# A change to a kernel

A Trainium2 kernel in Tile. Each change is traced through the code before it is run; then its result is given, and at the end why.

## The inputs

From the reference program:

~~~python
D_MODEL = 1024
BATCH = 1
SEQ = 512
DEPTH = 1
GM_GROUPS = 4
GM_DIM = 128
GM_WIDTH = GM_GROUPS * GM_DIM
GM_CHUNK = 128
GDN_HEADS = 4
GDN_DK = 128
GDN_DV = 128
GDN_QK_WIDTH = GDN_HEADS * GDN_DK
GDN_V_WIDTH = GDN_HEADS * GDN_DV
GDN_CONV = 4
GDN_CHUNK = 64
D_MIX = GM_WIDTH + GDN_V_WIDTH
IN_SPLITS = (GM_WIDTH, 2 * GM_WIDTH, 2 * GM_WIDTH + GDN_QK_WIDTH, 2 * GM_WIDTH + 2 * GDN_QK_WIDTH, 2 * GM_WIDTH + 2 * GDN_QK_WIDTH + GDN_V_WIDTH, 2 * GM_WIDTH + 2 * GDN_QK_WIDTH + 2 * GDN_V_WIDTH, 2 * GM_WIDTH + 2 * GDN_QK_WIDTH + 2 * GDN_V_WIDTH + GDN_HEADS)
IN_COLS = IN_SPLITS[-1] + GDN_HEADS
N_EXPERTS = 32
TOP_K = 4
D_FF = D_MODEL
SWIGLU_LIMIT = 7.0
SWIGLU_ALPHA = 1.702
MOE_BLOCK = 256
N_MOD = 6
EPS = 1e-6
kernel_name = 'hybrid_gmlp_gdn_moe_adaln'
_drawn_inputs = setup_inputs
def setup_inputs(seed: int = 0) -> dict:
    key = jax.random.key(seed)
    ks = jax.random.split(key, 24)
    L, D = DEPTH, D_MODEL
    def nrm(k, shape, s):
        return s * jax.random.normal(k, shape, jnp.float32)
    return {
        'x': nrm(ks[0], (BATCH, SEQ, D), 1.0),
        'c': nrm(ks[1], (BATCH, D), 1.0),
        'w_ada': nrm(ks[2], (L, D, N_MOD * D), 0.5 * D ** -0.5),
        'b_ada': nrm(ks[3], (L, N_MOD * D), 0.02),
        'norm1_w': 1.0 + nrm(ks[4], (L, D), 0.05),
        'w_in': nrm(ks[5], (L, D, IN_COLS), D ** -0.5),
        'gm_vnorm_w': 1.0 + nrm(ks[6], (L, GM_GROUPS, GM_DIM), 0.05),
        'gm_w_spatial': nrm(ks[7], (L, GM_GROUPS, GM_CHUNK, GM_CHUNK), GM_CHUNK ** -0.5),
        'gm_b_spatial': 1.0 + nrm(ks[8], (L, GM_GROUPS, GM_CHUNK), 0.1),
        'gdn_conv_w': nrm(ks[9], (L, GDN_CONV, 2 * GDN_QK_WIDTH + GDN_V_WIDTH), GDN_CONV ** -0.5),
        'gdn_a_log': jnp.log(jax.random.uniform(ks[10], (L, GDN_HEADS), jnp.float32, 1.0, 16.0)),
        'gdn_dt_bias': jnp.log(jnp.expm1(jax.random.uniform(ks[11], (L, GDN_HEADS), jnp.float32, 1e-3, 1e-1))),
        'gdn_onorm_w': 1.0 + nrm(ks[12], (L, GDN_DV), 0.05),
        'w_out': nrm(ks[13], (L, D_MIX, D), D_MIX ** -0.5),
        'norm2_w': 1.0 + nrm(ks[14], (L, D), 0.05),
        'w_router': nrm(ks[15], (L, D, N_EXPERTS), D ** -0.5),
        'b_router': nrm(ks[16], (L, N_EXPERTS), 0.01),
        'w_gu': nrm(ks[17], (L, N_EXPERTS, D, 2 * D_FF), D ** -0.5),
        'b_gu': nrm(ks[18], (L, N_EXPERTS, 2 * D_FF), 0.02),
        'w_down': nrm(ks[19], (L, N_EXPERTS, D_FF, D), D_FF ** -0.5),
        'b_down': nrm(ks[20], (L, N_EXPERTS, D), 0.02),
        'norm_f_w': 1.0 + nrm(ks[21], (D,), 0.05),
    }
def setup_inputs(seed=0):
    import zlib
    import numpy as np
    out = dict(_drawn_inputs(seed))
    spreads = {}
    factors = {'norm1_w': 2.702,
     'gm_vnorm_w': 6.891,
     'gm_b_spatial': 2.859,
     'gdn_dt_bias': 3.218,
     'gdn_onorm_w': 5.553,
     'b_router': 36.959,
     'b_gu': 47.136,
     'b_down': 56.497,
     'norm2_w': 6.921}
    for name, (base, spread) in spreads.items():
        noise = np.random.default_rng([zlib.crc32(name.encode()), seed]).standard_normal(out[name].shape)
        drawn = base * np.exp(spread * noise) if base else spread * noise
        out[name] = jnp.asarray(drawn.astype(out[name].dtype))
    for name, factor in factors.items():
        out[name] = (out[name] * factor).astype(out[name].dtype)
    return out
~~~

## The kernel

This version passes the check below. Parts that the changes do not touch are left out, as marked.

~~~python
from contextlib import ExitStack
import concourse.bass as bass
import concourse.tile as tile
from concourse import mybir
F32 = mybir.dt.float32
F32R = mybir.dt.float32r
BF16 = mybir.dt.bfloat16
I32 = mybir.dt.int32
U32 = mybir.dt.uint32
AF = mybir.ActivationFunctionType
OP = mybir.AluOpType
AX = mybir.AxisListType
PSUM = bass.MemoryType.PSUM
DRAM = bass.MemoryType.DRAM
P = 128
SEQ = 512
D = 1024
KC = D // P
NT = SEQ // P
NE = 32
TOPK = 4
EPS = 1e-6
NEG = -1e30
COL_U, COL_GV, COL_Q, COL_K, COL_V, COL_Z, COL_AB = 0, 512, 1024, 1536, 2048, 2560, 3072
N_CHUNK = 8
CH = 64
CAP = 512
UNIT = 64
N_RING = 13
N_W = 4
N_STAGE = 2
N_MS = 3
N_EARLY = 8
# ... lines 34 to 40 stand in the diff
                 gdn_conv_w, gdn_a_log, gdn_dt_bias, gdn_onorm_w, w_out, norm2_w, w_router,
                 b_router, w_gu, b_gu, w_down, b_down, norm_f_w, out, dbg=None, n_exp=NE):
    nc = tc.nc
    V, S, G, T = nc.vector, nc.scalar, nc.gpsimd, nc.tensor
    top = ExitStack()
    const = top.enter_context(tc.tile_pool(name="const", bufs=1, side="left"))
    r0 = top.enter_context(tc.tile_pool(name="r0", bufs=1, side="left"))
    ry = ExitStack()
    yp = ry.enter_context(tc.tile_pool(name="yp", bufs=1, side="right"))
    pps = ExitStack()
    psB = pps.enter_context(tc.tile_pool(name="psB", bufs=8, space=PSUM))
    def show(name, t):
        if dbg is not None and name in dbg:
            nc.gpsimd.dma_start(dbg[name], t)
    def mm(o, l, r, start=True, stop=True):
        T.matmul(o, l, r, start=start, stop=stop, skip_group_check=True)
    def bank(shape=None):
        return psB.tile(shape or [P, 512], F32, name="bank", tag="bank")
    def rsqrt(dst, src, pool):
        shp = [P, src.free_size()]
        a = pool.tile(shp, F32, name=f"rs{shp[1]}", bufs=2)
        y = pool.tile(shp, F32, name=f"ry{shp[1]}", bufs=2)
        V.tensor_scalar(a.bitcast(I32), src.bitcast(I32), 1, None, op0=OP.logical_shift_right)
        V.tensor_scalar(y.bitcast(I32), a.bitcast(I32), -1.0, 1597463007.0, op0=OP.mult, op1=OP.add)
        for i in range(3):
            V.scalar_tensor_tensor(a, y, -0.5, y, op0=OP.mult, op1=OP.mult)
            V.tensor_tensor(a, a, src, op=OP.mult)
            V.scalar_tensor_tensor(dst if i == 2 else y, a, 1.5, y, op0=OP.add, op1=OP.mult)
    pro = ExitStack()
    pp = pro.enter_context(tc.tile_pool(name="pro", bufs=1, side="right", reuse_waits="tile"))
    pre = ExitStack()
    pq = pre.enter_context(tc.tile_pool(name="pre", bufs=1, side="right"))
# ... lines 73 to 80 left out
    xts = [pq.tile([P, D], F32, name=f"x{t}") for t in range(NT)]
# ... lines 82 to 92 left out
    G.iota(jp, pattern=[[1, P]], base=0, channel_multiplier=-1)
    ident = const.tile([P, P], F32, name="ident")
    V.tensor_scalar(ident, jp, 0.0, None, op0=OP.is_equal)
# ... lines 96 to 99 left out
    T.transpose(cols_ps, vt, ident[0:125, 0:125])
# ... lines 101 to 107 left out
    def load_half(src, i, mul=None):
        nk = src.shape[0] // P // 2
        w = pp.tile([P, 1024], F32, name="w", bufs=N_STAGE)
        w3 = w.rearrange("p (k c) -> p k c", k=nk)
        nc.sync.dma_start(w3, src[i * nk * P:(i + 1) * nk * P, :].rearrange("(k p) c -> p k c", p=P))
        if mul is not None:
            G.tensor_tensor(w3, w3, mul, op=OP.mult)
        hi = pp.tile([P, 1024], F32R, name="whi", bufs=N_W)
        lo = pp.tile([P, 1024], F32R, name="wlo", bufs=N_W)
        S.activation(hi, w, AF.Copy)
        G.tensor_tensor(lo, w, hi.bitcast(F32), op=OP.subtract)
# ... lines 119 to 130 left out
    def ahead(n):
        while len(ready) < min(n_used[0] + n, len(order)):
            src, i = order[len(ready)]
            f = len(ready) - n_in
            g1f = (f // 2) % 2
            ready.append(load_half(src, i, g1row[:, None, g1f * 512:(g1f + 1) * 512].to_broadcast([P, 2, 512])
# ... lines 137 to 141 left out
    def proj_half(ps, w, i, j):
        hi, lo = w
        js = slice(j * P, (j + 1) * P)
        n = 0
        for a, b in ((hi, hhi), (lo, hhi), (hi, hlo)):
            for k in range(4):
                mm(ps, a[:, k, js], b[:, i * 4 + k, :], start=i == 0 and n == 0, stop=i == 1 and n == 11)
                n += 1
    hT = r0.tile([P, KC, SEQ], F32, name="hT", tag="f16")
    ss = pq.tile([P, NT], F32, name="ss")
    sq = pq.tile([P, D], F32, name="sq")
    for t in range(NT):
        S.activation(sq, xts[t], AF.Square, accum_out=ss[:, t:t + 1])
    V.tensor_scalar(ss, ss, 1.0 / D, EPS, op0=OP.mult, op1=OP.add)
    rsqrt(ss, ss, pq)
    for t in range(NT):
        V.tensor_scalar(xts[t], xts[t], ss[:, t:t + 1], None, op0=OP.mult)
    for kk in range(2):
        for t in range(NT):
            ps = bank([P, 4, P])
            for j in range(4):
                k = kk * 4 + j
                T.transpose(ps[:, j, :], xts[t][:, k * P:(k + 1) * P], ident)
            S.activation(hT[:, kk * 4:kk * 4 + 4, t * P:(t + 1) * P], ps, AF.Copy)
    sel2 = const.tile([P, 2], F32, name="sel2")
    V.tensor_tensor(sel2[:, 0:1], ident[:, 0:1], ident[:, 32:33], op=OP.add)
    V.tensor_tensor(sel2[:, 1:2], ident[:, 64:65], ident[:, 96:97], op=OP.add)
    g1row = pp.tile([P, D], F32, name="g1row")
    g2f = r0.tile([P, D], F32, name="g2f")
# ... lines 171 to 174 left out
    def modulate(half):
        mrow = bank()
        for k in range(KC):
            for s_ in range(2):
                g = s_ * 2 + k % 2
                mm(mrow[g * 32:g * 32 + 32, :], c_act[:, k:k + 1].to_broadcast([P, 32]),
# ... lines 181 to 186 left out
        ks = slice(half * 4, half * 4 + 4)
# ... lines 188 to 190 left out
        for k in range(half * 4, half * 4 + 4):
            V.tensor_scalar(hT[:, k, :], hT[:, k, :], s1[:, k:k + 1], sh1[:, k:k + 1],
                            op0=OP.mult, op1=OP.add)
            S.activation(hhi[:, k, :], hT[:, k, :], AF.Copy)
            V.tensor_tensor(hlo[:, k, :], hT[:, k, :], hhi[:, k, :].bitcast(F32), op=OP.subtract)
# ... lines 196 to 198 left out
    fps = [bank() for _ in range(6)]
# ... lines 200 to 207 left out
    gds = ExitStack()
    gd = gds.enter_context(tc.tile_pool(name="gd", bufs=1, side="right", reuse_waits="tile"))
    ivs = ExitStack()
# ... lines 211 to 215 left out
    V.tensor_scalar(tri64, jp64, 0.0, None, op0=OP.is_ge)
    strict64 = gd.tile([P, CH], F32, name="strict64")
    V.tensor_scalar(strict64, jp64, 0.0, None, op0=OP.is_gt)
    id64 = gd.tile([P, CH], F32, name="id64")
    V.tensor_scalar(id64, jp64, 0.0, None, op0=OP.is_equal)
    mneg = gd.tile([P, CH], BF16, name="mneg")
    V.tensor_scalar(mneg, jp64, 0.0, NEG, op0=OP.is_lt, op1=OP.mult)
    ident_b = gd.tile([P, P], BF16, name="ident_b")
    V.tensor_copy(ident_b, ident)
# ... lines 225 to 229 left out
    V.scalar_tensor_tensor(tribd, jp, 0.0, bd1, op0=OP.is_ge, op1=OP.mult)
    ii = gd.tile([P, 32], I32, name="ii")
    G.iota(ii, pattern=[[1, 32]], base=0, channel_multiplier=0)
    pi = gd.tile([P, 32], I32, name="pi")
    G.iota(pi, pattern=[[0, 32]], base=0, channel_multiplier=1)
# ... lines 235 to 238 left out
    V.tensor_tensor(id32, ta[:, 2, :], ii, op=OP.is_equal)
    for n in range(5):
# ... lines 241 to 244 left out
        V.tensor_tensor(tb[:, 0, :], ta[:, 0, :], ta[:, 1, :], op=OP.is_equal)
        V.tensor_scalar(ta[:, 0, :], ta[:, 2, :], n, None, op0=OP.logical_shift_right)
        V.tensor_tensor(tb[:, 1, :], ta[:, 0, :], ta[:, 1, :], op=OP.is_equal)
        V.tensor_tensor(lvl[:, n, :], tb[:, 0, :], tb[:, 1, :], op=OP.subtract)
    V.tensor_scalar(lvl, lvl, 0.0, None, op0=OP.max)
# ... lines 250 to 254 left out
    def conv_silu(ps, blk, dst):
        t = gd.tile([P, SEQ], F32, name="cv", tag="cv", bufs=3)
        S.activation(t, ps, AF.Copy, scale=convc(3, blk))
        for j in (2, 1, 0):
            d = 3 - j
            V.scalar_tensor_tensor(t[:, d:SEQ], ps[:, 0:SEQ - d], convc(j, blk), t[:, d:SEQ],
                                   op0=OP.mult, op1=OP.add)
        S.activation(dst, t.rearrange("p (c i) -> p c i", i=CH), AF.Silu)
    def bc_col(a, n):
        return a[:, :, None].to_broadcast([P, a.shape[1], n])
# ... lines 265 to 267 left out
    S.activation(wab2[:, :, 0:8], wab, AF.Copy)
    V.tensor_tensor(wab2[:, :, 8:16], wab, wab2[:, :, 0:8].bitcast(F32), op=OP.subtract)
    alog = gd.tile([P, 2], F32, name="alog")
    dtb = gd.tile([P, 2], F32, name="dtb")
    for hb in range(2):
        for dst, src in ((alog, gdn_a_log), (dtb, gdn_dt_bias)):
            S.dma_start(dst[hb * 64:hb * 64 + 64, :],
                        bass.AP(tensor=src.tensor, offset=src.offset + hb, ap=[[0, 64], [2, 2]]))
# ... lines 276 to 283 left out
    def gates():
        si = gd.tile([16, 2, 2, 2], I32, name="si")
        G.iota(si, pattern=[[1, 2], [4, 2], [2, 2]], base=0, channel_multiplier=0)
        sp = gd.tile([16, 8], I32, name="sp")
        G.iota(sp, pattern=[[0, 8]], base=0, channel_multiplier=1)
        V.tensor_scalar(sp, sp, 7, None, op0=OP.bitwise_and)
        sab = gd.tile([16, 2, 4], F32, name="sab")
        V.tensor_tensor(sab.rearrange("p a b -> p (a b)"), si.rearrange("p a b c -> p (a b c)"), sp, op=OP.is_equal)
# ... lines 292 to 308 left out
        V.tensor_tensor(ga, ga, dtb[:, None, :].to_broadcast([P, N_CHUNK, 2]), op=OP.add)
        V.scalar_tensor_tensor(tmp(0), ga, -1.0, ga, op0=OP.mult, op1=OP.min)
        S.activation(tmp(1), tmp(0), AF.Exp)
        V.tensor_scalar(tmp(2), tmp(1), 2.0, None, op0=OP.add)
        V.reciprocal(tmp(3), tmp(2))
        V.tensor_tensor(tmp(4), tmp(1), tmp(3), op=OP.mult)
        V.tensor_tensor(tmp(5), tmp(4), tmp(4), op=OP.mult)
# ... lines 316 to 318 left out
        V.scalar_tensor_tensor(tmp(6), tmp(6), 1.0, tmp(4), op0=OP.add, op1=OP.mult)
        V.tensor_scalar(ga, ga, 0.0, None, op0=OP.max)
        V.scalar_tensor_tensor(ga, tmp(6), 2.0, ga, op0=OP.mult, op1=OP.add)
# ... lines 322 to 325 left out
        S.activation(tmp(7), beta, AF.Exp, scale=-1.0)
        V.tensor_scalar(tmp(7), tmp(7), 1.0, None, op0=OP.add)
# ... lines 328 to 346 left out
    V.tensor_scalar(trif, jp, 0.0, None, op0=OP.is_ge)
# ... lines 348 to 354 left out
    def ada_rest():
# ... lines 356 to 364 left out
        for part in range(2, 6):
            if part in (3,):
# ... lines 367 to 383 left out
                dst = sh2 if part == 3 else s2
# ... lines 385 to 405 left out
            if part == 2:
                for half in range(2):
                    fs = slice(half * 512, (half + 1) * 512)
                    ps = bank()
                    mm(ps, ones, acc[:, fs])
                    V.tensor_tensor(g1row[:, fs], g1row[:, fs], ps, op=OP.add)
            elif part == 5:
                for half in range(2):
                    fs = slice(half * 512, (half + 1) * 512)
                    ps = bank()
                    mm(ps, ones, acc[:, fs])
                    V.tensor_tensor(g2f[:, fs], g2f[:, fs], ps, op=OP.add)
            else:
                ps = bank([P, KC])
                for i in range(KC):
                    mm(ps[:, i:i + 1], acc[:, i * P:(i + 1) * P], one_col)
                dst = sh2 if part == 3 else s2
# ... lines 423 to 433 left out
    def proj(use):
        ps = [bank() for _ in range(2)]
# ... lines 436 to 454 left out
    def fill(n):
# ... lines 456 to 485 left out
    V.tensor_tensor(wsT, pw, rep(trif, 4), op=OP.mult)
# ... lines 487 to 492 left out
    V.tensor_tensor(gt, bc_col(gaf, CH), rep(tri64, NC2), op=OP.mult)
# ... lines 494 to 496 left out
        mm(gr, ident_b, rep(mneg, 8), start=True, stop=False)
# ... lines 498 to 519 left out
    V.tensor_tensor(brk, bef, rk, op=OP.mult)
    V.tensor_tensor(b2, brk, rk, op=OP.mult)
    V.tensor_tensor(mt, mt, bc_col(b2, CH), op=OP.mult)
    V.tensor_tensor(rki, ssk[:, 0, :], rk, op=OP.mult)
    V.tensor_tensor(kd, edf, rk, op=OP.mult)
    V.tensor_tensor(bkd, brk, kd, op=OP.mult)
# ... lines 526 to 590 left out
    V.tensor_tensor(xfe, xf, bc_col(egf, CH), op=OP.mult)
    V.tensor_tensor(xfv, xf, bc_col(rki, CH), op=OP.mult)
# ... lines 593 to 610 left out
    G.tensor_tensor(qkt, qkt, bc_col(rk, CH), op=OP.mult)
    ktk = gd.tile([P, NC2, P], F32, name="ktk")
    vtk = gd.tile([P, NC2, P], F32, name="vtk")
    for src, dst in ((kT, ktk), (vT, vtk)):
# ... lines 615 to 629 left out
    xp = top.enter_context(tc.tile_pool(name="xp", bufs=1, side="left", reuse_waits="tile"))
# ... lines 631 to 633 left out
    dp = top.enter_context(tc.tile_pool(name="dp", bufs=1, space=DRAM))
    n_rows = SEQ * TOPK
    y_rows = dp.tile([n_rows + CAP, D], F32, name="y_rows")
# ... lines 637 to 643 left out
    def bias_parts():
        for q in range(6):
            src = b_down[0, :, (q - 4) * 512:(q - 3) * 512] if q > 3 else b_gu[0, :, q * 512:(q + 1) * 512]
# ... lines 647 to 658 left out
    for _ in background:
# ... lines 660 to 674 left out
            u = gd.tile([P, SEQ], F32, name="gu", tag="cv", bufs=3)
# ... lines 676 to 717 left out
    def out_mm(part, w, f, t):
        ts, fs = slice(t * P, (t + 1) * P), slice(f * 512, f * 512 + 512)
        ps = bank()
# ... lines 721 to 752 left out
    rows = [slice(0, 64), slice(64, 128)]
    pairs = [(hb, hp) for hb in range(2) for hp in range(2)]
    on = gd.tile([P, 2, NC2], F32, name="on")
# ... lines 756 to 763 left out
        V.tensor_tensor(on0, on0, on1, op=OP.mult)
# ... lines 765 to 774 left out
    for ch in range(N_CHUNK):
# ... lines 776 to 792 left out
        if ch < N_CHUNK - 1:
            for hb in range(2):
                ps = bank([P, 2, P])
# ... lines 796 to 801 left out
                else:
                    V.tensor_copy(st[:, hb], ps)
        fill(2)
        for hb, hp in pairs:
            mm(po[rows[hb], 1, hp, :], qkt[rows[hb], ch * 2 + hp, :], vn[rows[hb], hp, :])
        if ch:
            for hp in range(2):
                S.activation(oo[:, ch * 2 + hp, :], po[:, 0, hp, :], AF.Copy, scale=eg[:, ch, hp:hp + 1])
# ... lines 810 to 815 left out
        fill(1)
# ... lines 817 to 823 left out
    while fill_from:
        fill(1)
    for f in late:
        f()
    for _ in background:
        pass
    split_yt(2)
    w = [take() for _ in range(4)]
# ... lines 832 to 838 left out
    xhi = r0.tile([P, NT, D], F32R, name="xhi", tag="f16")
    xlo = [None] * NT
    inv = xp.tile([P, NT], F32, name="inv")
    posm = xp.tile([P, NT, NE], F32, name="posm")
    wts = xp.tile([P, NT, TOPK], F32, name="wts")
    lg = xp.tile([P, NT, NE], F32, name="lg")
    chosen = xp.tile([P, NT, NE], F32, name="chosen")
    top1 = xp.tile([P, NT], F32, name="top1")
    slots = xp.tile([P, NT, TOPK], I32, name="slots")
# ... lines 848 to 854 left out
    moe = ExitStack()
    moe_sb = ExitStack()
# ... lines 857 to 859 left out
    def load_chunk(i):
        p, j = divmod(i, 12)
        if p >= n_exp:
            return
        t = ring[i % N_RING]
        e = bass.ds(ids[p], 1) if p else slice(0, 1)
# ... lines 866 to 871 left out
    op = ExitStack()
    ow = op.enter_context(tc.tile_pool(name="ow", bufs=1, side="left", reuse_waits="tile"))
    iota_i = ow.tile([P, P], I32, name="iota_i")
    G.iota(iota_i, pattern=[[1, P]], base=0, channel_multiplier=0)
    iota = xp.tile([P, P], F32, name="iota")
    V.tensor_copy(iota, iota_i)
    iota32 = iota[:, 0:NE]
    strict_b = ow.tile([P, P], BF16, name="strict_b")
    V.tensor_scalar(strict_b, jp, 0.0, None, op0=OP.is_gt)
# ... lines 881 to 887 left out
    V.tensor_tensor(wr2, wr, s2[:, :, None].to_broadcast([P, KC, NE]), op=OP.mult)
# ... lines 889 to 891 left out
    for k in range(KC):
        mm(lps, sh2[:, k:k + 1].to_broadcast([P, P]), wr[:, k, :], start=k == 0, stop=k == KC - 1)
    V.tensor_tensor(lb, lb, lps, op=OP.add)
# ... lines 895 to 897 left out
    def norm2(t):
        xt = ow.tile([P, D], F32, name="xt", bufs=2)
        ss = ow.tile([P, 2], F32, name="ss2", bufs=2)
        S.activation(xt, x2[t], AF.Square, accum_out=ss[:, 0:1])
        V.tensor_scalar(ss[:, 0:1], ss[:, 0:1], 1.0 / D, EPS, op0=OP.mult, op1=OP.add)
        rsqrt(ss[:, 1:2], ss[:, 0:1], ow)
        V.tensor_scalar(xt, x2[t], ss[:, 1:2], None, op0=OP.mult)
        V.tensor_tensor(inv[:, t:t + 1], ss[:, 0:1], ss[:, 1:2], op=OP.mult)
        xns.append(xt)
    def parts(t):
        S.activation(xhi[:, t, :], xns[t], AF.Copy)
        xlo[t] = xp.tile([P, D], F32R, name=f"xlo{t}", tag=f"x2_{t}")
        G.tensor_tensor(xlo[t], xns[t], xhi[:, t, :].bitcast(F32), op=OP.subtract)
    def logits(t):
        xnT = ow.tile([P, KC, P], F32, name="xnT", bufs=2)
        for kk in range(2):
            ps = bank([P, 4, P])
            for j in range(4):
                k = kk * 4 + j
                T.transpose(ps[:, j, :], xns[t][:, k * P:(k + 1) * P], ident)
            S.activation(xnT[:, kk * 4:kk * 4 + 4, :], ps, AF.Copy)
# ... lines 919 to 921 left out
        V.tensor_tensor(lg[:, t, :], lps, lb, op=OP.add)
        if dbg is not None and "lg" in dbg:
            G.dma_start(dbg["lg"][t * P:(t + 1) * P, :], lg[:, t, :])
        mx = ow.tile([P, 8], F32, name="mx", bufs=2)
        ix = ow.tile([P, 8], U32, name="ix", bufs=2)
        ixf = ow.tile([P, TOPK], F32, name="ixf", bufs=2)
        V.max(mx, lg[:, t, :])
        V.max_index(ix, mx, lg[:, t, :])
        V.tensor_copy(ixf, ix[:, 0:TOPK])
        m = chosen[:, t, :]
        V.tensor_scalar(m, iota32, ixf[:, 0:1], None, op0=OP.is_equal)
        for k in range(1, TOPK):
            V.scalar_tensor_tensor(m, iota32, ixf[:, k:k + 1], m, op0=OP.is_equal, op1=OP.add)
        V.tensor_copy(mb[:, t, :], m)
        V.tensor_copy(top1[:, t:t + 1], mx[:, 0:1])
# ... lines 937 to 973 left out
    V.scalar_tensor_tensor(posm, pos_ps, 1.0, chosen, op0=OP.add, op1=OP.mult)
    V.tensor_scalar(posm, posm, -1.0, None, op0=OP.add)
    if dbg is not None and "x2" in dbg:
        for t in range(NT):
            xd_ = ow.tile([P, D], F32, name="xd_")
            V.tensor_tensor(xd_, xhi[:, t, :].bitcast(F32), xlo[t].bitcast(F32), op=OP.add)
            V.tensor_scalar(xd_, xd_, inv[:, t:t + 1], None, op0=OP.mult)
            G.dma_start(dbg["x2"][:, t, :], xd_)
# ... lines 982 to 984 left out
    if not n_exp:
# ... lines 986 to 988 left out
    mp = moe_sb.enter_context(tc.tile_pool(name="mp", bufs=2, side="right", reuse_waits="tile"))
    psT2 = moe.enter_context(tc.tile_pool(name="psT2", bufs=2, space=PSUM))
    psG = moe.enter_context(tc.tile_pool(name="psG", bufs=6, space=PSUM))
    def row_slice(row, n):
        return slice(row, row + n) if isinstance(row, int) else bass.ds(row, n)
    def gather(pcol, n, h):
        pm = mp.tile([P, NT, P], F32R, name="pm", tag="ati", bufs=1)[:, :, 0:n]
        for t in range(NT):
            V.tensor_scalar(pm[:, t, :], iota[:, 0:n], pcol[:, t:t + 1], None, op0=OP.is_equal)
        xg = mp.tile([P, 2, 512], F32, name="xg", tag="sg", bufs=1)[0:n]
        for b in range(2):
            gp_ = psT2.tile([P, 512], F32, name="t")[0:n]
# ... lines 1001 to 1003 left out
            S.activation(xg[:, b, :], gp_, AF.Copy)
        def finish(b):
            tp = psT2.tile([P, 4, P], F32, name="t")[:, :, 0:n]
            for j in range(4):
                T.transpose(tp[:, j], xg[:, b, j * P:(j + 1) * P], ident[0:n, 0:n])
            cs = slice(b * 4, b * 4 + 4)
            V.tensor_tensor(h[:, cs], tp, s2[:, cs, None].to_broadcast([P, 4, n]), op=OP.mult)
            V.tensor_tensor(h[:, cs], h[:, cs], sh2[:, cs, None].to_broadcast([P, 4, n]), op=OP.add)
        return finish
    n_split = [0]
    def split_w(w):
        hi = mp.tile([P, 512], F32R, name="whi", bufs=SPLIT_BUFS)
        lo = mp.tile([P, 512], F32R, name="wlo", bufs=SPLIT_BUFS)
        S.activation(hi, w, AF.Copy)
        n_split[0] += 1
        (V if n_split[0] % POOL_EVERY else G).tensor_tensor(lo, w, hi.bitcast(F32), op=OP.subtract)
        return hi, lo
    def swiglu(sums, w, small=False):
        n = sums[0][0].shape[0]
        g, u, sg = ((mp.tile([P, 256], F32, name=nm + "x", bufs=1) if small else
                     mp.tile([P, D], F32, name=nm, bufs=1))[0:n] for nm in ("gate", "up", "sg"))
        for i, (gate, up) in enumerate(sums):
            g_, u_, s_ = (a[:, i * w:i * w + w] for a in (g, u, sg))
            V.tensor_scalar(g_, gate, 7.0, None, op0=OP.min)
            S.activation(s_, g_, AF.Sigmoid, scale=1.702)
# ... lines 1029 to 1032 left out
    class Unit:
        def __init__(self, e, n, first, h, row):
            self.e, self.n, self.h, self.first = e, n, h, first
            self.small = first > 0 and n == 32
            self.row = row + first if first else row
            self.ng, self.w = P // n, D * n // P
            self.lsel = sel[:, e:e + 1].to_broadcast([96, n])
        def gu_start(self):
            n, w = self.n, self.w
            ps = [psG.tile([P, 512], F32, name="gu") for _ in range(2 if n == 64 else 1)]
            if n == 64:
                self.gate, self.up = ps[0], ps[1]
            else:
                self.gate, self.up = ps[0][:, 0:w], ps[0][:, w:2 * w]
            self.both = None if n == 64 else ps[0].rearrange("p (i c) -> p i c", i=2)
            self.gu_mm(self.lsel, b3[:, 0:2 * D], True, False)
        def gu_mm(self, l, src, start, stop):
            n, w = self.n, self.w
            if self.both is not None:
                v = src.rearrange("p (i c) -> p i c", i=2)
                for b in range(self.ng):
                    mm(self.both[b * n:b * n + n], l, v[:, :, b * w:b * w + w], start=start, stop=stop)
                return
            for i, o in ((0, self.gate), (1, self.up)):
                for b in range(self.ng):
                    mm(o[b * n:b * n + n, :], l, src[:, i * D + b * w:i * D + b * w + w], start=start, stop=stop)
        def gu_chunk(self, k, wt):
            self.gu_mm(self.h[:, k, :], wt, False, k == KC - 1)
        def act(self):
            self.a = swiglu([(self.gate, self.up)], self.w, self.small)
        def turn(self):
            nj = self.w // P
            t = psG.tile([P, 4, P], F32, name="gu")[:, 0:nj]
            for j in range(nj):
                T.transpose(t[:, j, :], self.a[:, j * P:(j + 1) * P], ident)
            self.at = mp.tile([P, 4, P], F32, name="at", tag="hx", bufs=1)[:, 0:nj]
            S.activation(self.at, t, AF.Copy)
        def down_mm(self, l, src, start, stop):
            n, w = self.n, self.w
            for b in range(self.ng):
                mm(self.dn[b * n:b * n + n, :], l, src[:, b * w:b * w + w], start=start, stop=stop)
        def down_start(self):
            self.dn = psG.tile([P, 512], F32, name="gu")[:, 0:self.w]
            self.down_mm(self.lsel, b3[:, 2 * D:3 * D], True, False)
        def down_chunk(self, f, src):
# ... lines 1078 to 1090 stand in the diff
            self.e, self.n, self.h, self.row = e, n, h, row
            self.lsel = sel[:, e:e + 1].to_broadcast([96, n])
        def gu_start(self):
            self.gu = [psG.tile([P, 512], F32, name="gu")[0:self.n] for _ in range(4)]
            for c in range(4):
                mm(self.gu[c], self.lsel, b3[:, c * 512:(c + 1) * 512], True, False)
        def gu_chunk(self, k, wt):
            hh, hl = self.h[k]
            for c in range(4):
                hi, lo = split_w(wt[:, c * 512:(c + 1) * 512])
                for a, b in ((hh, hi), (hl, hi), (hh, lo)):
                    mm(self.gu[c], a, b, False, k == KC - 1 and b is lo)
        def act(self):
            self.a = swiglu([(self.gu[c], self.gu[2 + c]) for c in range(2)], 512)
        def turn(self):
            n = self.n
            self.at = mp.tile([P, KC, P], F32R, name="ati", bufs=1)[:, :, 0:n]
            self.al = mp.tile([P, KC, P], F32R, name="atl", bufs=1)[:, :, 0:n]
            for c in range(2):
                t = psG.tile([P, 4, P], F32, name="gu")[:, :, 0:n]
                for j in range(4):
                    T.transpose(t[:, j, :], self.a[:, (c * 4 + j) * P:(c * 4 + j + 1) * P], ident[0:n, 0:n])
                cs = slice(c * 4, c * 4 + 4)
                S.activation(self.at[:, cs, :], t, AF.Copy)
                V.tensor_tensor(self.al[:, cs, :], t, self.at[:, cs, :].bitcast(F32), op=OP.subtract)
        def down_start(self):
            self.dn = [psG.tile([P, 512], F32, name="gu")[0:self.n] for _ in range(2)]
            for c in range(2):
                mm(self.dn[c], self.lsel, b3[:, 2 * D + c * 512:2 * D + (c + 1) * 512], True, False)
        def down_chunk(self, f, src):
            for c in range(2):
# ... lines 1122 to 1133 stand in the diff
    h_hi = mp.tile([P, KC, P], F32R, name="hhi", bufs=1)
    h_lo = mp.tile([P, KC, P], F32R, name="hlo", bufs=1)
    def shifted(e, first):
        pc = mp.tile([P, NT], F32, name="pc")
        V.tensor_scalar(pc, posm[:, :, e], float(-first), None, op0=OP.add)
        return pc
    def run(e, units, fill):
        w = [ring[(e * 12 + j) % N_RING] for j in range(12)]
        for u in units:
            u.gu_start()
        for k in range(KC):
            for u in units:
                u.gu_chunk(k, w[k])
            if e == 0 and fill and k == 0:
                order_pos()
            if e == 0 and fill and k == ORDER_AT:
# ... lines 1150 to 1154 left out
            if fill and (e or k >= ORDER_AT):
                load_chunk(e * 12 + k + N_RING)
            if fill and e == n_exp - 1:
                early(k)
        for u in units:
            u.act()
        finish = fill[0]() if fill else None
        if finish:
            finish(0)
        for u in units:
            u.turn()
# ... lines 1166 to 1173 stand in the diff
        small = [u for u in units if u.small]
        units = [u for u in units if not u.small]
        for u in small:
            for f in range(KC):
                u.down_chunk(f, wd[f])
        for f in range(KC):
            for u in units:
                u.down_chunk(f, wd[f])
# ... lines 1182 to 1190 stand in the diff
        return gather(posm[:, :, e], P, h_next)
    def split_h(e):
        if e >= n_exp:
            return
        for c in range(2):
            cs = slice(c * 4, c * 4 + 4)
            S.activation(h_hi[:, cs], h_next[:, cs], AF.Copy)
            V.tensor_tensor(h_lo[:, cs], h_next[:, cs], h_hi[:, cs].bitcast(F32), op=OP.subtract)
    def more(e, n, first):
        h = mp.tile([P, KC, 64], F32, name="hx", bufs=1)[:, :, 0:n]
        finish = gather(shifted(e, first), n, h)
        for b in range(2):
            finish(b)
        return Unit(e, n, first, h, rows[e])
    oz = mp.tile([NE, 170], F32, name="oz", bufs=1)
    o_pm, o_cc, o_num, o_first = oz[:, 96:128], oz[:, 128:129], oz[:, 129:130], oz[:, 130:131]
    o_ccp, o_pmt = oz[:, 131:132], oz[:, 132:164]
    def order_pos():
        i32, io = ident[0:NE, 0:NE], iota[0:NE, 0:NE]
        key, tmp, one = (oz[:, q * 32:q * 32 + 32] for q in range(3))
        a, b, c = (oz[:, q:q + 1] for q in (164, 165, 166))
        V.scalar_tensor_tensor(key, cntf, 32.0, io, op0=OP.mult, op1=OP.subtract)
        V.memset(key[:, 0:1], 65536.0)
        V.memset(one, 1.0)
        for col, src in ((a, key), (o_cc, cntf), (o_num, io)):
            V.scalar_tensor_tensor(tmp, src, 1.0, i32, op0=OP.mult, op1=OP.mult, accum_out=col)
        V.scalar_tensor_tensor(tmp, key, a, one, op0=OP.is_gt, op1=OP.mult, accum_out=b)
        V.tensor_scalar(a, b, 4.0, 1.0, op0=OP.mult, op1=OP.add)
        V.tensor_scalar(c, b, -4.0, 116.0, op0=OP.mult, op1=OP.add)
        V.tensor_tensor(a, a, c, op=OP.min)
        V.tensor_scalar(c, a, 31.0, 30.0, op0=OP.is_ge, op1=OP.mult)
        V.tensor_tensor(a, a, c, op=OP.subtract)
        V.scalar_tensor_tensor(a, b, 32.0, a, op0=OP.mult, op1=OP.min)
        V.scalar_tensor_tensor(a, b, 29.0, a, op0=OP.is_ge, op1=OP.max)
        V.scalar_tensor_tensor(c, b, 30.0, b, op0=OP.is_ge, op1=OP.mult)
        V.tensor_tensor(a, a, c, op=OP.max)
        V.tensor_scalar(o_pm, io, a, None, op0=OP.is_equal)
    def order_rows():
        o = psT2.tile([P, 512], F32, name="t")
        mm(o[0:1, 0:32], o_num, o_pm)
        mm(o[0:1, 32:64], o_cc, o_pm)
        for q in range(3):
            mm(o[q * 32:q * 32 + 32, 64:96], ident[0:NE, 0:NE], o_pm)
        mm(o[0:NE, 96:97], o_pm, o_cc)
        T.transpose(o[0:NE, 97:129], o_pm, ident[0:NE, 0:NE])
# ... lines 1236 to 1243 left out
    def order_slots():
        pt = psT2.tile([P, 4, P], F32, name="t")[0:NE]
        for t in range(NT):
            T.transpose(pt[:, t, :], posm[:, t, :], ident)
        post = mp.tile([P, 4, P], F32, name="post", tag="sg", bufs=1)[0:NE]
        S.activation(post, pt, AF.Copy)
        o = psT2.tile([P, 512], F32, name="t")
        mm(o[0:1, 128:160], o_ccp, strict32)
        mm(o[0:NE, 160:161], strict32, o_ccp)
        V.tensor_copy(offs, o[0:1, 128:160])
        V.tensor_copy(o_first, o[0:NE, 160:161])
        for t in range(NT):
# ... lines 1256 to 1261 stand in the diff
        S.activation(lg, lg, AF.Exp)
        V.tensor_tensor(lg, lg, chosen, op=OP.mult)
# ... lines 1264 to 1269 stand in the diff
                V.scalar_tensor_tensor(junk, posm[:, t, :], sf[:, t, k:k + 1], lg[:, t, :], op0=OP.is_equal,
                                       op1=OP.mult, accum_out=wts[:, t, k:k + 1])
        V.tensor_scalar(sf, sf, -1.0, None, op0=OP.add)
        V.tensor_copy(slots, sf[:, :, 0:TOPK])
# ... lines 1274 to 1279 stand in the diff
            return
        ids[p] = nc.values_load(eids[0:1, p:p + 1], engines=[E_.SP], min_val=0, max_val=NE - 1,
                                skip_runtime_bounds_check_because="a permutation of the experts")
    def load_kind(p):
        if p >= n_exp:
            return
        kinds[p] = nc.values_load(cls[0:1, p:p + 1], engines=engines, min_val=0, max_val=5,
                                  skip_runtime_bounds_check_because="five comparisons summed")
    def load_row(p):
        if p >= n_exp:
            return
        rows[p] = nc.values_load(offs[0:1, p:p + 1], engines=[E_.SP, E_.Pool], min_val=0, max_val=n_rows,
                                 skip_runtime_bounds_check_because="sums of counts that sum to 2048")
    load_kind(0)
    finish = gather_into(0)
    for b in range(2):
        finish(b)
    split_h(0)
    def after_act(e):
        if e == 0:
            order_slots()
        return gather_into(e + 1)
    end = [ring[((n_exp - 1) * 12 + j) % N_RING] for j in range(12)] + [ring[(n_exp * 12) % N_RING]]
# ... lines 1303 to 1325 stand in the diff
            if e == 1:
                load_kind(1)
            load_kind(e + 1)
            load_id(e + 1)
# ... lines 1330 to 1336 stand in the diff
                for f in range(192, CAP, 64):
                    with tc.If(n_e > f):
                        run(e, [more(e, 64, f)], None)
            if arm < 2:
                units = [Unit(e, 32 * arm + 32, 0, h[:, :, 0:32 * arm + 32], rows[e])]
# ... lines 1342 to 1365 stand in the diff
_INS = ['x', 'c', 'w_ada', 'b_ada', 'norm1_w', 'w_in', 'gm_vnorm_w', 'gm_w_spatial', 'gm_b_spatial',
        'gdn_conv_w', 'gdn_a_log', 'gdn_dt_bias', 'gdn_onorm_w', 'w_out', 'norm2_w', 'w_router',
        'b_router', 'w_gu', 'b_gu', 'w_down', 'b_down', 'norm_f_w']
_OUTS = [((1, 512, 1024), 'float32')]
def kernel(**inputs):
    import numpy as _np
    import concourse.bacc as _bacc
    from concourse.bass_utils import run_bass_kernel_spmd as _run
    nc = _bacc.Bacc("TRN2", target_bir_lowering=False, num_devices=1)
    arrays, args = {}, []
    for name in _INS:
        a = _np.ascontiguousarray(inputs[name])
# ... lines 1378 to 1387 left out
~~~

## The check

Each version is built for the chip and then run in the instruction-level simulator with its race detector on. The run must end, and the outputs must be finite and agree with the reference within bounds. A version can fail by a data race, a semaphore race, a deadlock, NaN or inf, wrong values, a read of memory that it has not written, or a refusal by the build. The simulator fills memory that was never written with NaN and refuses most reads of bytes that still belong to an earlier tile. Tile gives a tile its slot at its first write; tiles of one tag take their slots in the order in which the code first writes them, while other ready work may be reordered; a deadlock over slots is found when the kernel is built.

## Change 1, to the kernel above

~~~diff
--- before.py
+++ after.py
@@ -34,7 +34,7 @@
 SPLIT_BUFS = 3
 POOL_EVERY = 1000
 ORDER_AT = 2
-N_BEFORE = 6
+N_PE = 2
 def row_bcast(src, offset, n, parts=P):
     return bass.AP(tensor=src.tensor, offset=src.offset + offset, ap=[[0, parts], [1, n]])
 def hybrid_block(tc, x, c, w_ada, b_ada, norm1_w, w_in, gm_vnorm_w, gm_w_spatial, gm_b_spatial,
@@ -1078,13 +1078,25 @@
             n, nj = self.n, self.w // P
             b, j = divmod(f, nj)
             self.down_mm(self.at[:, j, b * n:b * n + n], src, False, f == KC - 1)
-        def store(self, queue):
+        def rows(self):
             yo = (mp.tile([P, 256], F32, name="yx", tag="sgx", bufs=1) if self.small else
                   mp.tile([P, D], F32, name="yo", bufs=1))[:, 0:self.w]
             for b in range(self.ng):
                 bs = slice(b * self.n, b * self.n + self.n)
                 V.tensor_tensor(yo[bs], self.dn[bs], g2f[bs, b * self.w:b * self.w + self.w], op=OP.mult)
-            queue.dma_start(y_rows[row_slice(self.row, self.n), :].rearrange("s (b d) -> b s d", b=self.ng), yo)
+            return yo
+        def store(self, queue):
+            queue.dma_start(y_rows[row_slice(self.row, self.n), :].rearrange("s (b d) -> b s d", b=self.ng), self.rows())
+        def merge(self, hot):
+            n, w = self.n, self.w
+            yo = self.rows()
+            for t in range(NT):
+                for c in range(2):
+                    ps = psT2.tile([P, 512], F32, name="t")
+                    for b in range(c * self.ng // 2, (c + 1) * self.ng // 2):
+                        bs = slice(b * n, b * n + n)
+                        mm(ps[:, b * w - c * 512:(b + 1) * w - c * 512], hot[bs, t, :], yo[bs])
+                    add_half(t, c, ps)
     class Wide:
         small = False
         def __init__(self, e, n, h, row):
@@ -1122,12 +1134,34 @@
                 hi, lo = split_w(src[:, c * 512:(c + 1) * 512])
                 for a, b in ((self.at, hi), (self.al, hi), (self.at, lo)):
                     mm(self.dn[c], a[:, f, :], b, False, f == KC - 1 and b is lo)
-        def store(self, queue):
+        def rows(self):
             yo = mp.tile([P, D], F32, name="yo", bufs=1)[0:self.n]
             for c in range(2):
                 cs = slice(c * 512, (c + 1) * 512)
                 V.tensor_tensor(yo[:, cs], self.dn[c], g2f[0:self.n, cs], op=OP.mult)
-            queue.dma_start(y_rows[row_slice(self.row, self.n), :], yo)
+            return yo
+        def store(self, queue):
+            queue.dma_start(y_rows[row_slice(self.row, self.n), :], self.rows())
+        def merge(self, hot):
+            yo = self.rows()
+            for t in range(NT):
+                for c in range(2):
+                    ps = psT2.tile([P, 512], F32, name="t")
+                    mm(ps, hot[0:self.n, t, :], yo[:, c * 512:(c + 1) * 512])
+                    add_half(t, c, ps)
+    def slot_hots(n):
+        hot = mp.tile([P, 2, NT, P], F32, name="hot", tag="gate", bufs=1)
+        for t in range(NT):
+            V.tensor_scalar(hot[:, 0, t].rearrange("p (b s) -> p b s", s=n),
+                            iota[:, None, 0:n].to_broadcast([P, P // n, n]),
+                            posm[:, t, n_exp - 1:n_exp], w_last[:, t:t + 1], op0=OP.is_equal, op1=OP.mult)
+        ps = psT2.tile([P, NT, P], F32, name="t")
+        for t in range(NT):
+            T.transpose(ps[:, t, :], hot[:, 0, t], ident)
+        S.activation(hot[:, 1], ps, AF.Copy)
+        return hot[:, 1]
+    def add_half(t, c, ps):
+        V.tensor_tensor(total[t][:, c * 512:(c + 1) * 512], total[t][:, c * 512:(c + 1) * 512], ps, op=OP.add)
     E_ = mybir.EngineType
     engines = [E_.PE, E_.Activation, E_.DVE, E_.SP, E_.Pool]
     h_next = mp.tile([P, KC, P], F32, name="hn", bufs=1)
@@ -1166,8 +1200,9 @@
         if finish:
             finish(1)
             fill[1]()
-        if fill and e == n_exp - 1:
-            add_rows(0, N_BEFORE)
+        final = fill and e == n_exp - 1
+        if final:
+            hot = slot_hots(P if type(units[0]) is Wide else units[0].n)
         for u in units:
             u.down_start()
         wd = [w[KC + f // 2][:, (f % 2) * D:(f % 2) * D + D] for f in range(KC)]
@@ -1182,9 +1217,10 @@
             if fill and f % 2:
                 load_chunk(e * 12 + KC + f // 2 + N_RING)
         for u in units + small:
-            u.store(nc.sync if fill and not u.small else G)
-        if fill and e == n_exp - 1:
-            add_rows(N_BEFORE, 12)
+            if final:
+                u.merge(hot)
+            else:
+                u.store(nc.sync if fill and not u.small else G)
     def gather_into(e):
         if e >= n_exp:
             return None
@@ -1256,6 +1292,7 @@
             mm(o[:, t * 32:t * 32 + 32], post[:, t, :], o_pm)
         o2 = psT2.tile([P, 512], F32, name="t")
         mm(o2[:, 0:32], o_first.to_broadcast([NE, P]), o_pmt)
+        mm(o2[:, 32:64], o_pm[:, n_exp - 1:n_exp].to_broadcast([NE, P]), ident[0:NE, 0:NE])
         V.tensor_tensor(posm, posm, o2[:, None, 0:32].to_broadcast([P, NT, NE]), op=OP.add)
         V.scalar_tensor_tensor(posm, posm, 1.0, chosen, op0=OP.add, op1=OP.mult)
         V.tensor_tensor(lg, lg, top1[:, :, None].to_broadcast([P, NT, NE]), op=OP.subtract)
@@ -1264,6 +1301,13 @@
         V.tensor_reduce(top1, lg, axis=AX.X, op=OP.add)
         V.reciprocal(top1, top1)
         V.tensor_tensor(lg, lg, top1[:, :, None].to_broadcast([P, NT, NE]), op=OP.mult)
+        last = mp.tile([P, NT, NE], F32, name="last", tag="sg", bufs=1)
+        V.tensor_tensor(last, lg, o2[:, None, 32:64].to_broadcast([P, NT, NE]), op=OP.mult)
+        V.tensor_reduce(w_last, last, axis=AX.X, op=OP.add)
+        V.tensor_scalar(top1, o[:, 0:128].rearrange("p (t e) -> p t e", t=NT)[:, :, n_exp - 1], float(P), None,
+                        op0=OP.is_lt)
+        V.tensor_tensor(last, last, top1[:, :, None].to_broadcast([P, NT, NE]), op=OP.mult)
+        V.tensor_tensor(lg, lg, last, op=OP.subtract)
         for t in range(NT):
             V.max(sf[:, t, :], posm[:, t, :])
             for k in range(TOPK):
@@ -1274,6 +1318,7 @@
         V.tensor_copy(posm, o[:, 0:128].rearrange("p (t e) -> p t e", t=NT))
     sf = mp.tile([P, NT, 8], F32, name="sf", bufs=1)
     junk = mp.tile([P, NE], F32, name="junk", bufs=1)
+    w_last = mp.tile([P, NT], F32, name="w_last", bufs=1)
     rows, kinds = {0: 0}, {}
     def load_id(p):
         if p >= n_exp or not p:
@@ -1303,23 +1348,20 @@
     def end_half(j, q):
         return end[j][:, q * D:(q + 1) * D]
     total = [end_half((12, 12, 0, 0)[t], t % 2) for t in range(NT)]
-    def fetch(t, k, dst):
-        G.indirect_dma_start(out=dst, out_offset=None, in_=y_rows[0:n_rows, :],
+    def fetched(m):
+        return end_half(1 + m % 14 // 2, m % 2)
+    def fetch(m):
+        t, k = divmod(m, TOPK)
+        G.indirect_dma_start(out=fetched(m), out_offset=None, in_=y_rows[0:n_rows, :],
                              in_offset=bass.IndirectOffsetOnAxis(ap=slots[:, t, k:k + 1], axis=0))
-    def add_row(t, k, src):
-        V.scalar_tensor_tensor(total[t], src, wts[:, t, k:k + 1], total[t], op0=OP.mult, op1=OP.add)
     def early(k):
         if k < 2:
             for t in (2 * k, 2 * k + 1):
                 S.activation(total[t], xhi[:, t, :].bitcast(F32), AF.Copy, scale=inv[:, t:t + 1])
                 V.scalar_tensor_tensor(total[t], xlo[t].bitcast(F32), inv[:, t:t + 1], total[t], op0=OP.mult, op1=OP.add)
-        if 0 < k < 7:
-            for q in range(2):
-                m = 2 * (k - 1) + q
-                fetch(m % NT, TOPK - 1 - m // NT, end_half(k, q))
-    def add_rows(m0, m1):
-        for m in range(m0, m1):
-            add_row(m % NT, TOPK - 1 - m // NT, end_half(1 + m // 2, m % 2))
+        if k:
+            fetch(2 * k - 2)
+            fetch(2 * k - 1)
     for e in range(n_exp):
         if e:
             load_row(e)
@@ -1330,7 +1372,7 @@
             load_id(e + 2)
         h = h_next
         for arm in tc.Switch(kinds[e], 6):
-            if arm == 5:
+            if arm == 5 or arm == 4 and e == n_exp - 1:
                 n_e = nc.values_load(cnt[0:1, e:e + 1], engines=engines, min_val=0, max_val=CAP,
                                      skip_runtime_bounds_check_because="at most 512 tokens")
                 run(e, [more(e, 64, 128)], None)
@@ -1342,24 +1384,38 @@
             else:
                 n = 96 if arm == 2 else P
                 units = [Wide(e, n, [(h_hi[:, k, 0:n], h_lo[:, k, 0:n]) for k in range(KC)], rows[e])]
-                if arm == 4:
+                if arm == 4 and e < n_exp - 1:
                     units.append(more(e, 32, 128))
-            run(e, units, (lambda: after_act(e), lambda: split_h(e + 1)))
+            with tc.manual_schedule(engines={E_.DVE}) if e == n_exp - 1 else ExitStack():
+                run(e, units, (lambda: after_act(e), lambda: split_h(e + 1)))
     nf = end_half(9, 0)
     S.dma_start(nf, row_bcast(norm_f_w, 0, D))
     ss = mp.tile([P, NT], F32, name="ssf", bufs=1)
-    for t in range(NT):
-        fetch(t, 0, end_half(7 + t // 2, t % 2))
-    for h in range(2):
-        s2_ = ss[:, 2 * h:2 * h + 2]
-        for t in (2 * h, 2 * h + 1):
-            add_row(t, 0, end_half(7 + t // 2, t % 2))
+    with tc.manual_schedule(engines={E_.DVE}):
+        for t in range(NT):
+            ps = [psG.tile([P, 512], F32, name="gu") for _ in range(2)]
+            for k in range(N_PE):
+                dg = mp.tile([P, P], F32, name="dg", tag="hx", bufs=1)
+                S.activation(dg, ident, AF.Copy, scale=wts[:, t, k:k + 1])
+                for c in range(2):
+                    mm(ps[c], dg, fetched(t * TOPK + k)[:, c * 512:(c + 1) * 512], k == 0, k == N_PE - 1)
+            if t == 0:
+                fetch(14)
+                fetch(15)
+            for k in range(N_PE, TOPK):
+                V.scalar_tensor_tensor(total[t], fetched(t * TOPK + k), wts[:, t, k:k + 1], total[t],
+                                       op0=OP.mult, op1=OP.add)
+                if k == N_PE:
+                    for c in range(2):
+                        add_half(t, c, ps[c])
             S.activation(end_half(10, t % 2), total[t], AF.Square, accum_out=ss[:, t:t + 1])
-        V.tensor_scalar(s2_, s2_, 1.0 / D, EPS, op0=OP.mult, op1=OP.add)
-        rsqrt(s2_, s2_, mp)
-        for t in (2 * h, 2 * h + 1):
-            V.scalar_tensor_tensor(total[t], total[t], ss[:, t:t + 1], nf, op0=OP.mult, op1=OP.mult)
-            (S, nc.sync)[t % 2].dma_start(out[0, t * P:(t + 1) * P, :], total[t])
+            if t % 2:
+                s2_ = ss[:, t - 1:t + 1]
+                V.tensor_scalar(s2_, s2_, 1.0 / D, EPS, op0=OP.mult, op1=OP.add)
+                rsqrt(s2_, s2_, mp)
+                for q in (t - 1, t):
+                    V.scalar_tensor_tensor(total[q], total[q], ss[:, q:q + 1], nf, op0=OP.mult, op1=OP.mult)
+                    (S, nc.sync)[q % 2].dma_start(out[0, q * P:(q + 1) * P, :], total[q])
     moe_sb.close()
     top.close()
     moe.close()
~~~

### Trace

1. Hunks in order.
- `N_BEFORE` is replaced by `N_PE = 2`.
- `Unit.store` is split into `rows()` and `store`. The new `Unit.merge` runs matmuls of `hot[bs, t, :]` by `yo[bs]` into `psT2` tiles (tag "t", 2 banks), then `add_half`.
- `Wide` gets the same split. New are `slot_hots` (tile `hot`, tag "gate", one `psT2` bank) and `add_half` (writes `total`).
- `run`: the last expert builds `hot` in place of `add_rows`.
- `run`: the last expert calls `merge` in place of `store`.
- `order_slots`: an extra matmul into `o2[:, 32:64]`.
- `order_slots`: `last` (tag "sg"), `w_last`, and `lg` reduced by `last`.
- `w_last` is declared.
- `fetch(m)` and `fetched(m)` use `end[1..7]`; all four k are fetched.
- Arm 4 of the last expert takes the overflow run.
- Arm 4 drops its small unit for the last expert, whose run gets a manual DVE order.
- Tail: k = 0, 1 are summed on TensorE through `dg` (tag "hx") into `psG`, and k = 2, 3 on VectorE.

2. `order_slots`. The new matmul gives `o2[p, 32+e] = o_pm[e, 31]`, a one-hot of the last expert in original numbering, which matches the order of `lg`. Its `start=True` clears written-bits in the bank but not data, so `o2[:, 0:32]` survives. Each new VectorE instruction has at most one PSUM tensor input. `last` takes the single "sg" slot after the final matmul read of `post`, and it is finished before `gather` writes `xg`. `top1` is reused only after its last multiply into `lg`. For a last-expert position below 128, `lg - last` is exactly 0, so that `wts` entry is 0. `w_last` is written at e == 0, long before `slot_hots` reads it.

3. `slot_hots`. `hot` is 2×4×128×4 = 4096 bytes, the size of `gate` [P, D]. It is written after `u.turn()`, the last reader of the swiglu result, and no swiglu follows in the final run. `posm[:, t, 31]` holds the position within the last expert, or -1 where unchosen. After the transpose, `hot[b*n+s, t, token]` is the weight, repeated for each block b. Both pointer scalars are fp32, and the layout is consistent.

4. Ring halves. `fetched(m)` maps m = 0, 1 to `end[1]`, m = 6, 7 to `end[4]`, m = 12, 13 to `end[7]`, and m = 14, 15 back to `end[1]`. `early(k)` writes `end[k]` after `gu_chunk(k, w[k])` has read it, for k = 1..7. The down weights `w[8..11]`, `total` (`end[12]`, `end[0]`), `nf` (`end[9]`) and the square scratch (`end[10]`) are disjoint from these. At t = 0 TensorE reads `fetched(0)` and `fetched(1)`, and only then are `fetch(14)` and `fetch(15)` traced. Their readers are t = 3, k = 2, 3. No half is overwritten before its use.

5. Does the gather read rows of `y_rows` that nobody wrote? `V.max(sf...)` sorts in descending order, so k = 0 is the highest slot, which is the last expert's row whenever a token chose it. The old code fetched k = 0 after the final `store`. Now the final run never stores, and `early(1)` fetches m = 0 (t = 0, k = 0). Those rows are covered in part by the padding of the preceding stores: position 30 writes n rows for a count c30, which leaves n − c30 spare rows. A row beyond that holds NaN unless it was filled earlier, and a weight of 0 does not cancel it. In `mm(ps[c], dg, fetched(...))` a single NaN partition spoils all 128 output rows. Lines 637 to 643 follow the declaration of `y_rows` and are left out, so a fill can be neither confirmed nor excluded. The fault is possible. It depends on those lines and on the counts, and it weakens when the last counts are small.

6. `Wide.merge` and the 64-row `Unit.merge`. Wide issues one matmul per `ps` tile, with K = n from partition 0. For n = 64, ng = 2 and w = 512: c = 0 gives `range(0, 1)` and c = 1 gives `range(1, 2)`. Each row tile therefore has its own tile and bank, and a bank is reused only after `add_half` has released it. Both cases are sound.

7. The 32-row `Unit.merge`. Here ng = 4 and w = 256. For c = 0, b runs over 0 and 1:
- `mm(ps[:, 0:256], hot[0:32, t, :], yo[0:32])`
- `mm(ps[:, 256:512], hot[32:64, t, :], yo[32:64])`

For c = 1 the operands start at partitions 64 and 96, with the same two column ranges. The Trainium skill, "TensorE: Matmul & The Clock Gate", states that the operands' start partition selects the row tile and that matmuls in different row groups run concurrently. Both outputs span all 128 partitions of one 2 KiB bank. The Trainium skill, "PSUM — Partial Sum Buffer", states that different row tiles must not access one bank at the same time, that software has to synchronise them, and that two such writes to one bank and quadrant raise the collision error. The two matmuls are neighbours on TensorE, both inputs are ready, and the columns are disjoint; they have queue order only. `gu_mm` and `down_mm` differ, since they spread column tiles over separate quadrants. No printed line separates this pair, and it occurs 8 times in arm 0.

8. Is arm 0 taken at e = 31? In `order_pos`, `c = b` for rank `b >= 30` and `a = max(a, c)`, so rank 31, the smallest count, lands at position 31. The mean count is 2048/32 = 64. The scaled inputs add router terms common to all tokens, so a smallest count of 32 or less is likely, though it cannot be computed here. Arm 0 builds a `Unit` with n = 32.

9. Overflow arms. For arms 4 and 5 at e = 31, `more(e, 64, 128)` runs with `fill` None, so `final` is false and it stores before the main run's fetches. Those positions keep their weight through `is_lt 128`. `hot` matches only positions 0..127, so nothing is counted twice.

10. Tail. The groups in `ps[0]` and `ps[1]` start at k = 0 and stop at k = 1, each in its own bank, taking 2 of 6 slots per t. `dg` is 512 bytes in the single "hx" slot and is rewritten after both matmuls have read it. `add_half` runs once per t, at `k == N_PE`. `ss` pairs are normalised at t = 1 and t = 3, after both squares. VectorE in program order waits only on work traced earlier, so no cycle forms.

11. Weighing. The row-tile pair of step 7 is unordered on every schedule once arm 0 runs, and step 8 makes that arm probable. The unwritten rows of step 5 rest on unseen lines and on the counts. Their NaN would reach arithmetic only in the tail, after `merge`, although a refusal at the gather itself would come earlier. A pass needs arm 1 or higher together with filled rows. The forecast is a PSUM bank conflict in the 32-row `Unit.merge`.

Verdict before the run: it fails with a data race (chance of passing: 27 in 100).

### Result

The version failed with a data race.

~~~text
PsumBankConflict: PSUM bank conflict (core 0): PE WRITE(t_94633) and the earlier PE WRITE(t_94633) both use PSUM bank 0, partitions 0-31, and nothing orders them: the earlier instruction is PE instruction #6533 and engine PE is only synchronized with PE instructions through #6532. PSUM collision: two Tensor Engine matmuls from different row tiles (stationary operands at SBUF partitions 0 and 32, tiling mode 32x128) write the same PSUM bank quadrant (partitions 0-127 and 0-127) without ordering. The PE array runs different row tiles of one tiling mode concurrently; on trn2 this is NRT error 1004 (PSUM_COLLISION) at 4 or more fp32 columns per matmul and silently wrong sums at 1-2 columns.
Prior Instruction I-94634 :  PE Matmult wait:S[Activation_49]>=2751 out=[dt.float32@t_94633_set:[[512, 128], [1, 256]]] in=[dt.float32@yo_94628_set:[[1024, 32], [1, 256]], dt.float32@hot_94580_set+512:[[1024, 32], [1, 128]]] start_tensor_calc=True stop_tensor_calc=True tile_size=(32, 128) tile_position=(0, 0)  update:S[PE_49]++1
Current Instruction I-94635 :  PE Matmult wait:S[DVE_49]>=5808 out=[dt.float32@t_94633_set+256:[[512, 128], [1, 256]]] in=[dt.float32@yo_94628_set+32768:[[1024, 32], [1, 256]], dt.float32@hot_94580_set+33280:[[1024, 32], [1, 128]]] start_tensor_calc=True stop_tensor_calc=True tile_size=(32, 128) tile_position=(32, 0)  update:S[PE_49]++1
~~~

## Trying a fix

Step 7 found this fault. The message's two writes to t_94633, at column 0 from stationary partition 0 (I-94634) and at +256 from partition 32 (I-94635), are its b = 0 and b = 1 for t = 0, c = 0; each row block needs its own `psT2` tile.

~~~diff
--- before.py
+++ after.py
@@ -1092,10 +1092,9 @@
             yo = self.rows()
             for t in range(NT):
-                for c in range(2):
-                    ps = psT2.tile([P, 512], F32, name="t")
-                    for b in range(c * self.ng // 2, (c + 1) * self.ng // 2):
-                        bs = slice(b * n, b * n + n)
-                        mm(ps[:, b * w - c * 512:(b + 1) * w - c * 512], hot[bs, t, :], yo[bs])
-                    add_half(t, c, ps)
+                for b in range(self.ng):
+                    bs, cs = slice(b * n, b * n + n), slice(b * w, b * w + w)
+                    ps = psT2.tile([P, 512], F32, name="t")[:, 0:w]
+                    mm(ps, hot[bs, t, :], yo[bs])
+                    V.tensor_tensor(total[t][:, cs], total[t][:, cs], ps, op=OP.add)
     class Wide:
         small = False
~~~

Neighbouring row tiles now write separate banks, and a bank returns only after the VectorE add that read it, so the 32-row case is sound. The 64-row case keeps its two full-width products. The pool stays at two banks, and the traced adds form no cycle. The remaining risk is step 5: the early gather of the last expert's rows may bring NaN that a zero weight does not cancel. That keeps the odds moderate. Chance of passing: 57 in 100.

The patched version passed the check.

The pass confirms that one `psT2` tile per row block clears the reported pair, whose two writes now go to separate banks. Later use of a bank waits for the `V.tensor_tensor` add that read it. The patch cures the fault. Where ng = 4 it gives up the shared 512-column bank: each t takes four 256-column adds in place of two of 512. The run also shows no failure from step 5's early gather for these inputs. The patched version was not run on a chip.

## Why change 1 failed

The deciding rule is in the Trainium skill, "PSUM — Partial Sum Buffer": different row tiles must not access one bank at the same time, and software has to order them. Before the change the last expert's rows went out through `store`, so no matmul read `yo` as row blocks.

A chip would be harmed whenever such a pair overlaps: the same page reports error 1004 at 4 or more fp32 columns, and these matmuls have 256 (not run on a chip).

The trace in hindsight. Step 7 decided it, naming the exact pair; its count of 8 pairs (4 × 2) holds. Its "both inputs are ready" is not shown for the reported pair: I-94635 carries a wait on `S[DVE_49]`, though that wait does not order the two writes. Step 8's "rank 31, the smallest count" is false as worded: `V.memset(key[:, 0:1], 65536.0)` pins expert 0 at rank 0, so rank 31 is the smallest among experts 1 to 31. Step 8 guessed the 32-row arm, and the tile size confirms it. Step 5 rested on left-out lines; the patched version keeps the early gather it suspected and passed, which settles it for these inputs in the simulator only. Step 10's "`add_half` runs once per t" is short by one: `for c in range(2)` calls it twice per t, once for each half.

To carry over. When a change adds matmuls of one tiling mode whose operands start at different SBUF partitions (0, 32, 64, 96), check whether two of them write the same PSUM bank and quadrant with neither a wait for the earlier one's completion nor an explicit drain between them: disjoint columns and queue order do not separate different row tiles of one tiling mode. Work it out for each unit size that the counts can select.
